# A change to a kernel

A Trainium2 kernel in Tile. Each change is traced through the code before it is run; then its result is given, and at the end why.

## The inputs

From the reference program:

~~~python
D_MODEL = 1024
BATCH = 1
SEQ = 1024
DEPTH = 1
CHUNK = 64
W_LRU = D_MODEL
LRU_HEADS = 16
LRU_HEAD_DIM = W_LRU // LRU_HEADS
CONV_WIDTH = 4
LRU_C = 8.0
W_POOL = D_MODEL
POOL_WINDOWS = (2, 4, 8, 16)
POOL_GROUPS = len(POOL_WINDOWS)
POOL_GROUP_DIM = W_POOL // POOL_GROUPS
LN_EPS = 1e-5
DEEPNORM_ALPHA = (2.0 * DEPTH) ** 0.25
DEEPNORM_BETA = (8.0 * DEPTH) ** -0.25
IN_WIDTH = 2 * W_LRU + 2 * W_POOL + 2 * D_MODEL
kernel_name = "hybrid_rglru_multiscale_pool_gated"
_drawn_inputs = setup_inputs
def setup_inputs(seed: int = 0) -> dict:
    key = jax.random.key(seed)
    ks = jax.random.split(key, 20)
    f32 = jnp.float32
    x = jax.random.normal(ks[0], (BATCH, SEQ, D_MODEL), f32)
    w_in = jax.random.normal(ks[1], (DEPTH, D_MODEL, IN_WIDTH), f32) * D_MODEL ** -0.5
    b_in = 0.01 * jax.random.normal(ks[2], (DEPTH, IN_WIDTH), f32)
    conv_w = jax.random.normal(ks[3], (DEPTH, CONV_WIDTH, W_LRU), f32) * CONV_WIDTH ** -0.5
    conv_b = 0.01 * jax.random.normal(ks[4], (DEPTH, W_LRU), f32)
    w_rgate = jax.random.normal(ks[5], (DEPTH, LRU_HEADS, LRU_HEAD_DIM, LRU_HEAD_DIM), f32) * LRU_HEAD_DIM ** -0.5
    b_rgate = 0.01 * jax.random.normal(ks[6], (DEPTH, W_LRU), f32)
    w_igate = jax.random.normal(ks[7], (DEPTH, LRU_HEADS, LRU_HEAD_DIM, LRU_HEAD_DIM), f32) * LRU_HEAD_DIM ** -0.5
    b_igate = 0.01 * jax.random.normal(ks[8], (DEPTH, W_LRU), f32)
    a_c = jax.random.uniform(ks[9], (DEPTH, W_LRU), f32, 0.9, 0.999)
    sig = a_c ** (1.0 / LRU_C)
    lru_lambda = jnp.log(sig) - jnp.log1p(-sig)
    w_pool = jax.random.normal(ks[10], (DEPTH, POOL_GROUPS, POOL_GROUP_DIM, POOL_GROUP_DIM), f32) * POOL_GROUP_DIM ** -0.5
    b_pool = 0.01 * jax.random.normal(ks[11], (DEPTH, W_POOL), f32)
    pool_scale = 1.0 + 0.1 * jax.random.normal(ks[12], (DEPTH, W_POOL), f32)
    w_proj_a = jax.random.normal(ks[13], (DEPTH, W_LRU, D_MODEL), f32) * (W_LRU ** -0.5 * DEEPNORM_BETA)
    w_proj_b = jax.random.normal(ks[14], (DEPTH, W_POOL, D_MODEL), f32) * (W_POOL ** -0.5 * DEEPNORM_BETA)
    w_out = jax.random.normal(ks[15], (DEPTH, D_MODEL, D_MODEL), f32) * (D_MODEL ** -0.5 * DEEPNORM_BETA)
    b_out = 0.01 * jax.random.normal(ks[16], (DEPTH, D_MODEL), f32)
    ln_gain = 1.0 + 0.02 * jax.random.normal(ks[17], (DEPTH, D_MODEL), f32)
    ln_bias = 0.02 * jax.random.normal(ks[18], (DEPTH, D_MODEL), f32)
    return {"x": x, "w_in": w_in, "b_in": b_in, "conv_w": conv_w, "conv_b": conv_b,
            "w_rgate": w_rgate, "b_rgate": b_rgate, "w_igate": w_igate, "b_igate": b_igate,
            "lru_lambda": lru_lambda, "w_pool": w_pool, "b_pool": b_pool, "pool_scale": pool_scale,
            "w_proj_a": w_proj_a, "w_proj_b": w_proj_b, "w_out": w_out, "b_out": b_out,
            "ln_gain": ln_gain, "ln_bias": ln_bias}
def setup_inputs(seed=0):
    import zlib
    import numpy as np
    out = dict(_drawn_inputs(seed))
    spreads = {}
    factors = {'b_in': 8.0,
     'conv_b': 8.0,
     'w_rgate': 2.686,
     'b_rgate': 200.0,
     'b_igate': 200.0,
     'b_pool': 8.0,
     'pool_scale': 6.966,
     'b_out': 6.838,
     'ln_gain': 23.812,
     'ln_bias': 24.028}
    for name, (base, spread) in spreads.items():
        noise = np.random.default_rng([zlib.crc32(name.encode()), seed]).standard_normal(out[name].shape)
        drawn = base * np.exp(spread * noise) if base else spread * noise
        out[name] = __import__('jax').numpy.asarray(drawn.astype(out[name].dtype))
    for name, factor in factors.items():
        out[name] = (out[name] * factor).astype(out[name].dtype)
    return out
~~~

## The kernel

This version passes the check below. Parts that the changes do not touch are left out, as marked.

~~~python
import re
from contextlib import ExitStack, contextmanager
import numpy as np
from numpy.lib.stride_tricks import as_strided
import concourse.bass as bass
import concourse.tile as tile
from concourse import mybir
from concourse._compat import with_exitstack
F32 = mybir.dt.float32
F32R = mybir.dt.float32r
AF = mybir.ActivationFunctionType
ALU = mybir.AluOpType
P = 128
S = 1024
D = 1024
NK = D // P
H = 512
ALPHA = 2.0 ** 0.25
LRU_C = 8.0
EPS = 1e-5
WINDOWS = (2, 4, 8, 16)
PAD = 16
WARM = 8
NW = 10
NR = 4
NWORK = 10
BANDWIDTH = 270e3
LATEST = 40.0
SWITCH = 4.0
HOLD = 0.3
AHEAD_OF = {"k": 6, "e": 2, "gr": 1, "x": 2}
C_BIN = 0
C_CONVB = 48
C_CONVW = 56
C_BR = 88
C_BI = 96
C_LAM = 104
C_BP = 112
C_PS = 120
NPC = 128
class Ref:
    def __init__(self, tile_, v, chain=()):
        self.tile, self.v, self.chain = tile_, v, chain
    @property
    def shape(self):
        return self.v.shape
    def _view(self, v, name, *a, **k):
        return Ref(self.tile, v, self.chain + ((name, a, k),))
    def __getitem__(self, key):
        return self._view(self.v[key], "__getitem__", key)
    def bitcast(self, dt):
        return self._view(self.v, "bitcast", dt)
    def unsqueeze(self, i):
        return self._view(np.expand_dims(self.v, i), "unsqueeze", i)
    def to_broadcast(self, shape):
        return self._view(np.broadcast_to(self.v, shape), "to_broadcast", shape)
    def rearrange(self, pattern, **sizes):
        left, right = ([[n for n in re.findall(r"\w+", t)] for t in re.findall(r"\([^)]*\)|\w+", side)]
                       for side in pattern.split("->"))
        dims = {}
        for names, n, st in zip(left, self.v.shape, self.v.strides):
            known = 1
            for m in names:
                known *= sizes.get(m, 1)
            for m in reversed(names):
                dims[m] = (sizes.get(m, n // known), st)
                st *= dims[m][0]
        shape, strides = [], []
        for names in right:
            for a, b in zip(names, names[1:]):
                assert dims[a][1] == dims[b][0] * dims[b][1], pattern
            n = 1
            for m in names:
                n *= dims[m][0]
            shape.append(n)
            strides.append(dims[names[-1]][1])
        off = self.offset()
        v = as_strided(as_strided(Ref.base, (off + 1,), (1,))[off:], shape, strides)
        return self._view(v, "rearrange", pattern, **sizes)
    base = np.zeros(1, np.int8)
    def offset(self):
        return self.v.__array_interface__["data"][0] - Ref.base.__array_interface__["data"][0]
    def region(self):
        f = self.tile.width
        r0, c0 = divmod(self.offset(), f)
        rn, cn = 0, 0
        for n, st in zip(self.v.shape, self.v.strides):
            if st >= f:
                rn += (n - 1) * (st // f)
            else:
                cn += (n - 1) * st
        return r0, r0 + rn, c0, c0 + cn
    def place(self):
        t = self.tile.placed()
        for name, a, k in self.chain:
            t = getattr(t, name)(*a, **k)
        return t
class Slot:
    def __init__(self, pool, shape, dt, tag, name):
        self.pool, self.args, self.tag, self.name = pool, (list(shape), dt), tag, name
        self.width = shape[-1] if pool.dram else int(np.prod(shape[1:]))
        self.rows = int(np.prod(shape)) // self.width
        self.real, self.users, self.writes, self.reads = None, [], [], []
        self.where, self.left, self.end = None, 0, 0.0
    def placed(self):
        if self.real is None:
            self.real = self.pool.real.tile(*self.args, tag=self.tag or self.name, name=self.name)
        return self.real
class Pool:
    def __init__(self, real, bufs, dram):
        self.real, self.bufs, self.dram = real, bufs, dram
        self.tags = {}
    def tile(self, shape, dt, tag=None, name=None):
        t = Slot(self, shape, dt, tag, name)
        strides = np.cumprod([1] + list(shape[:0:-1]))[::-1]
        return Ref(t, as_strided(Ref.base, shape, strides))
class Task:
    __slots__ = ("i", "eng", "op", "args", "kw", "outs", "ins", "deps", "users", "time", "wait", "table", "due",
                 "start", "end", "left", "ready", "chain", "dma", "new")
class Plan:
    TABLES = {AF.Sigmoid: {"sig"}, AF.Tanh: {"sig", "exp", "silu"}, AF.Exp: {"exp"}, AF.Sqrt: {"sqrt"}, AF.Silu: {"silu"}}
    def __init__(self, tc):
        self.tc, self.tasks, self.chained, self.last = tc, [], [set()], {}
        for name, eng in (("tensor", "PE"), ("vector", "DVE"), ("scalar", "ACT"), ("gpsimd", "POOL"), ("sync", "SP")):
            setattr(self, name, Engine(self, name, eng))
    @contextmanager
    def in_order(self, *engines):
        self.chained.append(set(engines))
        yield
        self.chained.pop()
    def add(self, name, eng, op, args, kw):
        t = Task()
        t.i, t.eng, t.op, t.args, t.kw = len(self.tasks), eng, (name, op), args, kw
        refs = [a for a in list(args) + list(kw.values()) if isinstance(a, Ref)]
        out = args[0]
        t.outs = [out] if isinstance(out, Ref) else []
        t.ins = refs[1:] if t.outs else refs
        t.deps, t.users, t.new = set(), [], []
        add = kw.get("accum_op") is not None or (op == "matmul" and not kw.get("start"))
        for refs, write in ((t.ins, False), (t.outs, True)):
            for r in refs:
                s = r.tile
                if t.i not in s.users[-1:]:
                    s.users.append(t.i)
                a0, a1, b0, b1 = g = r.region()
                for old in ((s.writes, s.reads) if write else (s.writes,)):
                    for (c0, c1, d0, d1), j in old:
                        if j != t.i and c0 <= a1 and a0 <= c1 and d0 <= b1 and b0 <= d1:
                            t.deps.add(j)
                if write:
                    for old in (s.writes, s.reads):
                        old[:] = [x for x in old if not (a0 <= x[0][0] and x[0][1] <= a1 and b0 <= x[0][2] and x[0][3] <= b1)]
                (s.writes if write else s.reads).append((g, t.i))
                if write and s.where is None and len(s.users) == 1:
                    t.new.append(s)
        t.chain = self.last.get(eng) if eng in ("PE", "POOL") or any(eng in c for c in self.chained) else None
        self.last[eng] = t.i
        self.cost(t, add)
        self.tasks.append(t)
    def cost(self, t, add):
        name, op = t.op
        out = t.args[0]
        n = int(np.prod(out.shape[1:])) if op != "dma_start" else 0
        t.table, t.dma = None, 0.0
        if op == "dma_start":
            src = t.args[1]
            size = 4 * int(np.prod(out.shape))
            both = isinstance(out, Ref) and out.tile.pool.dram and not (isinstance(src, Ref) and not src.tile.pool.dram)
            t.dma = size * (2 if both else 1) / BANDWIDTH
            t.time = 1.05 if t.eng == "POOL" else 0.07
            t.wait = t.time + 1.6 + t.dma
        elif t.eng == "PE":
            rows = t.args[1].shape[0]
            t.time = (n / 2400 + 0.0134) * (0.5 if rows < P else 1.0)
            t.wait = t.time + 0.2
        elif t.eng == "ACT":
            func = t.args[2] if op == "activation" else None
            t.table = self.TABLES.get(func)
            t.time = 0.105 + n * 0.00093 if op == "activation" and func is not AF.Identity else 0.12 + n * 0.00083
            t.wait = t.time + 0.14
        elif t.eng == "DVE":
            if op == "tensor_tensor_scan":
                t.time = 0.06 + n * 0.0021
            elif op in ("tensor_scalar", "memset"):
                t.time = 0.07 + n * (0.00076 if out.tile.name.startswith("xc") else 0.00054)
            elif op == "bn_stats":
                t.time = 0.56
            elif op == "scalar_tensor_tensor" and isinstance(t.args[2], Ref) and n == S:
                t.time = 1.30
            else:
                t.time = 0.065 + n * 0.001045
            t.wait = t.time + 0.14
        else:
            t.time = 0.15 + n * 0.002
            t.wait = t.time + 0.1
    def order(self):
        T = self.tasks
        for t in T:
            for j in t.deps:
                T[j].users.append(t.i)
        clock, pos = 1.5, []
        ideal = {}
        for t in T:
            if t.eng == "PE":
                ideal[t.i] = clock
                clock += t.time
            pos.append(clock)
        for t in reversed(T):
            t.due = ideal.get(t.i, pos[t.i] + LATEST)
            for u in t.users:
                t.due = min(t.due, T[u].due - t.wait)
        tags = {}
        for t in T:
            t.left, t.ready, t.start = len(t.deps), 0.0, None
            for s in t.new:
                s.left = len(s.users)
                if s.tag and not s.pool.dram:
                    tags.setdefault(s.tag, ([0.0] * s.pool.bufs, []))[1].append(s)
        free = {e: 0.0 for e in ("PE", "DVE", "ACT", "POOL", "SP")}
        waiting = {e: [] for e in free}
        pe = [t for t in T if t.eng == "PE"]
        state = {"table": None, "bw": 0.0, "pe": 0}
        def slots(t, now, commit=False):
            when = now
            for s in t.new:
                if s.tag and not s.pool.dram:
                    times, queue = tags[s.tag]
                    ahead = queue.index(s)
                    if ahead >= AHEAD_OF.get(s.tag, 1) or len(times) <= ahead:
                        return None
                    when = max(when, sorted(times)[ahead])
                    if commit:
                        queue.remove(s)
                        times.remove(max((x for x in times if x <= now), default=min(times)))
            return when
        def begin(t, now):
            slots(t, now, True)
            if t.table and state["table"] not in t.table:
                now += 1.29
                state["table"] = min(t.table)
            t.start = now
            free[t.eng] = now + t.time
            if t.dma:
                state["bw"] = max(now + t.time + 1.2, state["bw"]) + t.dma
                t.end = state["bw"] + 0.4
            else:
                t.end = now + t.wait
            for u in t.users:
                u = T[u]
                u.left -= 1
                u.ready = max(u.ready, t.end)
                if u.left == 0 and u.eng != "PE":
                    waiting[u.eng].append(u)
            for r in {x.tile: x for x in t.outs + t.ins}:
                r.left -= 1
                r.end = max(r.end, t.end)
                if r.left == 0 and r.tag and not r.pool.dram:
                    tags[r.tag][0].append(r.end)
        for t in T:
            if t.left == 0 and t.eng != "PE":
                waiting[t.eng].append(t)
        now, done = 0.0, 0
        while done < len(T):
            moved = True
            while moved:
                moved = False
                while state["pe"] < len(pe) and pe[state["pe"]].left == 0:
                    t = pe[state["pe"]]
                    when = slots(t, max(free["PE"], t.ready))
                    if when is None:
                        break
                    begin(t, when)
                    state["pe"] += 1
                    done += 1
                    moved = True
                for e in ("ACT", "DVE", "SP", "POOL"):
                    if free[e] > now:
                        continue
                    can, soon = [], []
                    for t in waiting[e]:
                        if t.chain is not None and T[t.chain].start is None:
                            continue
                        when = slots(t, max(now, t.ready))
                        if when is None:
                            continue
                        if when <= now:
                            can.append(t)
                        elif when < now + 3.0:
                            soon.append((when, t))
                    if e == "ACT":
                        key = lambda t: (t.due + (SWITCH if t.table and state["table"] not in t.table else 0.0), t.i)
                    else:
                        key = lambda t: (t.due, t.i)
                    for t in sorted(can, key=key):
                        end = now + t.time + (1.29 if t.table and state["table"] not in t.table else 0.0)
# ... lines 296 to 310 left out
            if done < len(T):
                if not times:
                    raise RuntimeError("stuck at %.1f: %s" % (now, [(t.op, t.args[0].tile.name if isinstance(t.args[0], Ref) else "", t.i) for e in waiting for t in waiting[e]][:20] + [[(k, len(v[0]), [s.name for s in v[1][:3]]) for k, v in tags.items()], T[pe[state["pe"]].i].args[0].tile.name]))
                now = min(times)
        return sorted(T, key=lambda t: (t.start, t.i))
    def emit(self):
        order = self.order()
        nc = self.tc.nc
        with self.tc.manual_schedule():
            for t in order:
                a = [x.place() if isinstance(x, Ref) else x for x in t.args]
                k = {n: x.place() if isinstance(x, Ref) else x for n, x in t.kw.items()}
                getattr(getattr(nc, t.op[0]), t.op[1])(*a, **k)
class Engine:
    def __init__(self, plan, name, eng):
        self.plan, self.name, self.eng = plan, name, eng
    def __getattr__(self, op):
        return lambda *a, **k: self.plan.add(self.name, self.eng, op, a, k)
@with_exitstack
def layer_kernel(ctx: ExitStack, tc: tile.TileContext, xq, x, w_in, par, wg, w_pool, wpa, wpb, w_out, rows, out):
    nc = Plan(tc)
    def pool(name, bufs, space=None):
        kw = {} if space is None else {"space": space}
        return Pool(ctx.enter_context(tc.tile_pool(name=name, bufs=bufs, **kw)), bufs, space is bass.MemoryType.DRAM)
# ... lines 335 to 337 left out
    rpool = pool("rpool", NR)
    kpool = pool("kpool", NWORK)
# ... lines 340 to 342 left out
    dram = pool("dram", 8, bass.MemoryType.DRAM)
    def xt(name, dt=F32R, shape=(P, 2, H)):
        return xpool.tile(list(shape), dt, tag="x", name=name)
    def wt(name, dt=F32R, shape=(P, 2, H)):
        return wpool.tile(list(shape), dt, tag="w", name=name)
    def rt(name, dt=F32, shape=(P, 2, H)):
        return rpool.tile(list(shape), dt, tag="r", name=name)
    def kt(name, dt=F32, w=S):
        return kpool.tile([P, w], dt, tag="k", name=name)
    def et(name):
        return epool.tile([P, H], F32, tag="e", name=name)
    def bank(name):
        return psum.tile([P, H], F32, tag="ps", name=name)
    HALF = [slice(0, H), slice(H, S)]
    V, A = nc.vector, nc.scalar
    par_sb = const.tile([P, NPC], F32, name="par_sb")
    def pcol(base, c):
        return par_sb[:, base + c:base + c + 1]
    def split(raw, hi, lo):
        A.copy(hi, raw)
        V.tensor_tensor(lo, raw, hi.bitcast(F32), ALU.subtract)
    def passes(ps, w, m, first, last):
        (wh, wl), (mh, ml) = w, m
        for i, (a, b) in enumerate(((wh, mh), (wh, ml), (wl, mh))):
            nc.tensor.matmul(ps, a, b, start=first and i == 0, stop=last and i == 2, skip_group_check=True)
    KQ = 4
    class Weights:
        def __init__(self, name, w1, w2):
            self.name, self.out, self.tiles = name, {}, {}
            self.ra, self.rb = rt(f"ra_{name}"), rt(f"rb_{name}")
            nc.sync.dma_start(self.ra, w1)
            nc.sync.dma_start(self.rb, w2)
        def pair(self, tag, js):
            hi, lo = self.tiles[tag] = wt(f"{tag}h_{self.name}"), wt(f"{tag}l_{self.name}")
            for i, j in enumerate(js):
                self.out[j] = (hi[:, i, :], lo[:, i, :])
            return hi, lo
        def split(self, tag, raw, js):
            split(raw, *self.pair(tag, js))
        def sums75(self, t=None):
            self.sb = self.rb if t is None else t
            V.tensor_tensor(self.sb[:, 1, :], self.rb[:, 0, :], self.rb[:, 1, :], ALU.add)
            V.tensor_tensor(self.sb[:, 0, :], self.ra[:, 0, :], self.rb[:, 0, :], ALU.add)
        def sums63(self, t=None):
            self.sa = self.ra if t is None else t
            V.tensor_tensor(self.sa[:, 0, :], self.sb[:, 1, :], self.ra[:, 0, :], ALU.add)
            V.tensor_tensor(self.sa[:, 1, :], self.sa[:, 0, :], self.ra[:, 1, :], ALU.add)
        def split4(self):
            hl = wt(f"wd_{self.name}")
            split(self.rb[:, 1, :], hl[:, 0, :], hl[:, 1, :])
            self.out[4] = (hl[:, 0, :], hl[:, 1, :])
# ... lines 394 to 407 left out
    def product(ps, w, X, j, first, last):
        for q in range(KQ):
            sl = slice(q * P, (q + 1) * P)
            passes(ps, (w[j][0][:, sl], w[j][1][:, sl]), X[j][q], first and q == 0, last and q == KQ - 1)
    class Group:
        def __init__(self, name, w, X, *takes):
            self.name, self.w, self.X, self.takes = name, w, X, takes
        def mul(self, ps, j, first, last):
            product(ps, self.w, self.X, j, first, last)
        def copied(self, n, ps):
            t = et(f"{n}_{self.name}")
            A.copy(t, ps)
            return t
        def take(self, i, *args):
            self.takes[i](*args)
        def m1(self):
            self.a = bank(f"a_{self.name}")
            self.mul(self.a, 1, True, False)
            self.t1 = self.copied("m1", self.a)
        def m2(self):
            e = bank(f"e_{self.name}")
            self.mul(e, 2, True, True)
            self.take(0, e, self.t1)
        def m6(self):
            self.mul(self.a, 6, False, False)
            self.u2 = self.copied("u2", self.a)
        def m7(self):
            self.c = bank(f"c_{self.name}")
            self.mul(self.c, 7, True, False)
            self.t7 = self.copied("m7", self.c)
        def m5(self):
            self.mul(self.a, 5, False, False)
            self.take(3, self.a, self.t7)
        def m4(self):
            self.mul(self.c, 4, False, True)
            self.take(2, self.c, self.u2)
        def m3(self):
            self.mul(self.a, 3, False, True)
            self.take(1, self.a)
        def sums(self, between):
            self.m7()
            between()
            self.a = bank(f"a_{self.name}")
            self.mul(self.a, 6, True, False)
            self.u2 = self.copied("u2", self.a)
            self.m4()
            self.m5()
        def rest1(self):
            b = bank(f"b_{self.name}")
            self.mul(b, 1, True, True)
            self.t1 = self.copied("m1", b)
            self.takes[4](self.t1)
        def rest3(self):
            self.mul(self.a, 3, False, True)
            self.take(1, self.a, self.t1)
    XA, ZA, XB, ZB, GA, GB = (8 * i for i in range(6))
    order = [("G", 0)]
    for c in range(6):
        order += [("A", c), ("G", c + 1)]
    order += [("A", 6), ("G", 7), ("A", 7)] + [("B", c) for c in range(NK)]
    def blocks_of(kind, c):
        if kind == "A":
            return XA + c, ZA + c
        if kind == "B":
            return XB + c, ZB + c
        sec = GA if c < 4 else GB
        return sec + c % 4, sec + c % 4 + 4
    def weights_steps(i):
        kind, c = order[i]
        n1, n2 = blocks_of(kind, c)
        return Weights(f"{kind}{c}", w_in[n1], w_in[n2])
    def load_group(i):
        w = weights_steps(i)
        for js in ("4", "75", "63 apart", "12") if i >= len(order) - 2 else ("12", "4", "75", "63"):
            w.step(js)
        return w.out
    gw = {}
    def load_g(c):
        raw = gpool.tile([P, P], F32, tag="gr", name=f"gr{c}")
        hi = gpool.tile([P, P], F32R, tag="gh", name=f"gh{c}")
        lo = gpool.tile([P, P], F32R, tag="gl", name=f"gl{c}")
        nc.sync.dma_start(raw, wg[c])
        split(raw, hi, lo)
        gw[c] = hi, lo
    HEAD = [slice(0, 64), slice(64, 128)]
    LO, HI = HEAD
    sc_a = const.tile([P, 8], F32, name="sc_a")
    sc_t = const.tile([P, 8], F32, name="sc_t")
    nps = const.tile([P, 8], F32, name="nps")
    def both(t, m1):
        for sl in HALF:
            V.tensor_tensor(t[:, sl], t[:, sl], m1, ALU.add)
    y_d = {n: dram.tile([NK, P, S], F32, tag=f"y{n}", name=f"y{n}") for n in "ab"}
    def negative(c):
        return HALF[1 if c < KQ else 0]
    def store_y(n, c, y):
        nc.gpsimd.dma_start(y_d[n][c], y)
    jobs = []
    pace = const.tile([P, 32], F32, name="pace")
    paced = const.tile([P, 32], F32, name="paced")
    def run_jobs(n, i=None, t=None):
        if jobs and i is not None:
            A.copy(pace[:, i:i + 1], t[:, 0:1])
            nc.gpsimd.tensor_copy(paced[:, i:i + 1], pace[:, i:i + 1])
        for _ in range(min(n, len(jobs))):
            jobs.pop(0)()
    def add_to(t, u):
        nc.gpsimd.dma_start(t, u, accum_op=ALU.add, max_dma_last_dim=2048)
    def summed(name, *terms):
        t = dram.tile([KQ, P, H], F32, tag=name, name=name)
        jobs.append(lambda: nc.gpsimd.dma_start(t, terms[0]))
        for u in terms[1:]:
            jobs.append(lambda: add_to(t, u))
        return t
    def weight_sums(n, w):
        a11, a12, a21, a22 = (w[KQ * i:KQ * i + KQ, :, KQ * k:KQ * k + KQ, :].rearrange("n p k m -> n p (k m)")
                              for i in range(2) for k in range(2))
        p1 = summed(f"p1{n}", a21, a22)
        p3 = summed(f"p3{n}", a11, a21)
        p2 = summed(f"p2{n}", a11, p1)
        src["w", n] = {1: a11, 2: a12, 4: a22, 5: p1, 6: p2, 7: p3, 3: summed(f"p4{n}", a12, p2)}
    def input_sums1(n):
        b11, b12 = (y_d[n][0:KQ, :, sl] for sl in HALF)
        t1 = summed(f"t1{n}", b11, b12)
        src["x", n] = {1: b11, 5: t1, 7: summed(f"t3{n}", b12), 6: summed(f"t2{n}", t1), 4: summed(f"t4{n}", t1)}
    def input_sums2(n):
        b21, b22 = (y_d[n][KQ:, :, sl] for sl in HALF)
        for j, u in ((6, b22), (7, b22), (4, b22), (4, b21)):
            jobs.append(lambda j=j, u=u: add_to(src["x", n][j], u))
        src["x", n].update({2: b21, 3: b22})
    src = {}
# ... lines 539 to 541 left out
        def c11(ps, m1):
            V.scalar_tensor_tensor(xp[:, 3:3 + H], ps, pcol(C_BIN + XA, c), m1, ALU.add, ALU.add)
        def c12(ps, rest=None):
            if rest is None:
                A.activation(xp[:, 3 + H:], ps, AF.Identity, bias=pcol(C_BIN + XA, c))
            else:
                V.scalar_tensor_tensor(xp[:, 3 + H:], ps, pcol(C_BIN + XA, c), rest, ALU.add, ALU.add)
        def c21(ps, u2):
            V.tensor_tensor(zt[:, HALF[0]], ps, u2, ALU.add)
        def c22(ps, m7):
            V.tensor_tensor(zt[:, HALF[1]], ps, m7, ALU.add)
        def c2(m1):
            both(zt, m1)
        return (xp, zt), (c11, c12, c21, c22, c2)
    def a_front(c, xp, zt):
        xc = kt(f"xc{c}")
        V.tensor_scalar(xc, xp[:, 0:S], pcol(C_CONVW, 4 * c), pcol(C_CONVB, c), ALU.mult, ALU.add)
        for j in range(1, 4):
            V.scalar_tensor_tensor(xc, xp[:, j:j + S], pcol(C_CONVW, 4 * c + j), xc, ALU.mult, ALU.add)
        xh, xl = kt(f"xch{c}", F32R), kt(f"xcl{c}", F32R)
        split(xc, xh, xl)
        A.activation(zt, zt, AF.Silu, bias=pcol(C_BIN + ZA, c), scale=-1.0)
        return xc, xh, xl
# ... lines 565 to 578 left out
        A.activation(a, r, AF.Exp, scale=sc_a[:, c:c + 1])
        t = r
        A.activation(t, r, AF.Tanh, scale=sc_t[:, c:c + 1])
# ... lines 582 to 596 left out
    sg_d = {sec: dram.tile([NK, P, S], F32, tag=f"sg{sec}", name=f"sg{sec}") for sec in (GA, GB)}
    def g_outputs(sec, d):
        t = [kt(f"sg{sec}_{d + 4 * i}") for i in range(2)]
        def done(i, h, src, scale):
            A.activation(t[i][:, HALF[h]], src, AF.Sigmoid, bias=pcol(C_BIN + sec, d + 4 * i), scale=scale)
        def c11(ps, m1):
            V.tensor_tensor(t[0][:, HALF[0]], ps, m1, ALU.add)
        def c12(ps, rest=None):
            if rest is not None:
                V.tensor_tensor(rest, ps, rest, ALU.add)
                ps = rest
            done(0, 1, ps, 1.0)
        def c21(ps, u2):
            V.tensor_tensor(t[1][:, HALF[0]], ps, u2, ALU.add)
        def c22(ps, m7):
            V.tensor_tensor(t[1][:, HALF[1]], ps, m7, ALU.add)
        def store(i):
            nc.gpsimd.dma_start(sg_d[sec][d + 4 * i], t[i])
        def finish():
            done(0, 0, t[0][:, HALF[0]], 1.0)
            store(0)
            A.activation(t[1], t[1], AF.Sigmoid, bias=pcol(C_BIN + sec, d + 4), scale=-1.0)
            store(1)
        def plain(i, ps):
            for h in range(2):
                done(i, h, ps[h], 1.0)
            store(i)
        def c2(m1):
            both(t[1], m1)
        finish.plain = plain
        return finish, (c11, c12, c21, c22, c2)
    rcnt = const.tile([P, PAD], F32, name="rcnt")
# ... lines 629 to 635 left out
        def c11(ps, m1):
            V.scalar_tensor_tensor(xp[:, PAD:PAD + H], ps, pcol(C_BIN + XB, c), m1, ALU.add, ALU.add)
        def c12(ps, rest=None):
            if rest is None:
                A.activation(xp[:, PAD + H:], ps, AF.Identity, bias=pcol(C_BIN + XB, c))
            else:
                V.scalar_tensor_tensor(xp[:, PAD + H:], ps, pcol(C_BIN + XB, c), rest, ALU.add, ALU.add)
        def c21(ps, u2):
            V.tensor_tensor(zt[:, HALF[0]], ps, u2, ALU.add)
        def c22(ps, m7):
            V.tensor_tensor(zt[:, HALF[1]], ps, m7, ALU.add)
        def c2(m1):
            both(zt, m1)
# ... lines 649 to 668 left out
        A.activation(zt, zt, AF.Silu, bias=pcol(C_BIN + ZB, c), scale=-1.0)
        szb[c] = zt
    wp = {}
    def load_wp(g):
        raw = epool.tile([P, 2, 2 * P], F32, tag="e", name=f"wpr{g}")
        hl = wt(f"wp{g}")
        nc.sync.dma_start(raw, w_pool[g].rearrange("(k p) d -> p k d", p=P))
        r2 = raw.rearrange("p k d -> p (k d)")
        split(r2, hl[:, 0, :], hl[:, 1, :])
        wp[g] = hl
    def b_pool(g):
        hl = wp[g]
        for m in range(2):
            c = 2 * g + m
            y = szb[c]
            for h in range(2):
                ps = bank(f"ps_pool{c}_{h}")
                for k in range(2):
                    sl = slice(k * 2 * P + m * P, k * 2 * P + (m + 1) * P)
                    mh, ml = mixed[2 * g + k]
                    passes(ps, (hl[:, 0, sl], hl[:, 1, sl]), (mh[:, HALF[h]], ml[:, HALF[h]]), k == 0, k == 1)
                V.scalar_tensor_tensor(y[:, HALF[h]], ps, pcol(C_BP, c), y[:, HALF[h]], ALU.add, ALU.mult)
            for sl in HALF:
                A.mul(y[:, sl], y[:, sl], nps[:, c:c + 1] if sl == negative(c) else pcol(C_PS, c))
            store_y("b", c, y)
        if g == 1:
            input_sums1("b")
# ... lines 696 to 709 left out
    def w0_part(t, n, a, b):
        return t[n].rearrange("p h (k m) -> p h k m", m=P)[:, :, a:b, :]
    def dma_w0(n, a, b):
        nc.sync.dma_start(w0_part(wr, n, a, b), w_in[first[n]].rearrange("p (h k) m -> p h k m", h=2)[:, :, a:b, :])
    def split_w0(n, a, b):
        split(*(w0_part(t, n, a, b) for t in (wr, wh, wl)))
    def dma_x(q, i, sl=slice(0, S)):
        nc.sync.dma_start(xr[q][i][:, sl], xq[q, i][:, sl])
    def quarter(q, kh, h):
        if kh == h:
            return x13[q][0][:, kh, :], x13[q][1][:, kh, :]
        t = x2[q] if kh else xb[q]
        return t[:, 0, :], t[:, 1, :]
    raws = {(0, 0): (0, 0), (1, 1): (0, 1), (0, 1): (1, 0), (1, 0): (1, 1)}
    def split_x(q, kh, h):
        i, p = raws[kh, h]
        split(xr[q][i][:, HALF[p]], *quarter(q, kh, h))
    ps0 = [[bank(f"ps_s{n}_{h}") for h in range(2)] for n in range(2)]
    def mm0(q, kh, h, n):
        sl = slice(q * P, (q + 1) * P)
        passes(ps0[n][h], (wh[n][:, kh, sl], wl[n][:, kh, sl]), quarter(q, kh, h),
               q == 0 and kh == h, q == KQ - 1 and kh != h)
# ... lines 732 to 745 left out
    X = {j: [None] * KQ for j in range(1, 8)}
# ... lines 747 to 755 left out
    def hi(raw, t):
        A.copy(t, raw)
    def lo(raw, t, u):
        V.tensor_tensor(u, raw, t.bitcast(F32), ALU.subtract)
    def sum57(q):
        t13[q] = xt(f"t13_{q}", F32)
        r = xr[q][0].rearrange("p (i s) -> p i s", i=2)
        V.tensor_tensor(t13[q], r, xr[q][1][:, HALF[0]].unsqueeze(1).to_broadcast((P, 2, H)), ALU.subtract)
    def hi57(q):
        hi(t13[q], x57[q][0])
    def lo57(q):
        lo(t13[q], *x57[q])
    def sum6(q):
        t24[q] = wt(f"t24_{q}", F32)
        V.scalar_tensor_tensor(t24[q][:, 0, :], t13[q][:, 0, :], -1.0, xr[q][0][:, HALF[1]], ALU.mult, ALU.subtract)
    def sum4(q):
        V.scalar_tensor_tensor(t24[q][:, 1, :], t24[q][:, 0, :], -1.0, xr[q][1][:, HALF[1]], ALU.mult, ALU.subtract)
    def hi64(q, i):
        hi(t24[q][:, i, :], x64[q][0][:, i, :])
    def lo64(q, i):
        lo(t24[q][:, i, :], *(t[:, i, :] for t in x64[q]))
# ... lines 777 to 789 left out
    def each(f, qs, *a):
        for q in qs:
            f(q, *a)
# ... lines 793 to 849 left out
    sp = const.tile([P, 8], F32, name="sp")
    y = const.tile([P, 8], F32, name="sp_y")
    z = const.tile([P, 8], F32, name="sp_z")
    z2 = const.tile([P, 8], F32, name="sp_z2")
    acc = const.tile([P, 8], F32, name="sp_acc")
    nl = const.tile([P, 8], F32, name="sp_nl")
# ... lines 856 to 872 left out
    prev_m3 = prev_end = None
    due, last, ends, W = {}, [], [], {}
    weight_sums("a", wpa)
    weight_sums("b", wpb)
    for i in range(1, len(order)):
        kind, c = order[i]
        if i + 1 < len(order):
            W[i + 1] = load_group(i + 1)
        if kind == "B" and c % 2 == 1:
            load_wp(c // 2)
        if i == 1:
            tiles = tiles0
        elif kind == "A":
            tiles, takes = a_outputs(c)
        elif kind == "B":
            tiles, takes = b_outputs(c)
        else:
            finish, takes = g_outputs(GA if c < 4 else GB, c % 4)
        if i > 1:
            g = Group(f"{kind}{c}", W.pop(i), X, *takes)
        def between():
            for f in due.pop(i, []):
                f()
            if prev_m3:
                prev_m3()
            if prev_end:
                prev_end()
        if i == 1:
            prev_m3 = None
        elif i >= len(order) - 2:
            g.sums(between)
            prev_m3 = None
            last.append(g)
        else:
            g.m1()
            g.m2()
            g.m7()
            between()
            g.m6()
            g.m4()
            g.m5()
            if kind == "B" and order[i - 1][0] == "A":
                for f in due.pop(i + 1, []):
                    f()
            prev_m3 = g.m3
        if i >= 2:
            run_jobs(1 if kind == "A" else 2, i, g.t7)
        if kind == "A":
            def prev_end(c=c, tiles=tiles, i=i):
                front = a_front(c, *tiles)
                due.setdefault(i + 2, []).append(lambda: a_gates(c, *front, tiles[1]))
        elif kind == "B":
            def prev_end(c=c, tiles=tiles, i=i):
                for _ in b_front(c, *tiles):
                    pass
                if c % 2 == 1:
                    due.setdefault(i + 2, []).append(lambda: b_pool(c // 2))
        else:
            prev_end = finish
        if i >= len(order) - 2:
            ends.append((c, *tiles))
            prev_end = None
    merge = ctx.enter_context(ExitStack())
    merge.enter_context(nc.in_order("DVE", "ACT", "SP"))
    steps = [("a", j) for j in (1, 2, 6, 5, 3, 7, 4)] + [("b", j) for j in (1, 2, 6, 7, 5, 4, 3)]
    KEEP = {"a": {6: 0, 5: 1}, "b": {6: 0, 7: 1}}
    ops, sgs = {}, {}
    def load(i, t):
        if i >= len(steps):
            return
        n, j = steps[i]
        for k in range(2):
            raw = (rt if t == "x" else wt)(f"{t}{n}{j}r{k}", F32)
            nc.sync.dma_start(raw, src[t, n][j][2 * k:2 * k + 2].rearrange("g p c -> p g c"))
            ops.setdefault(i, []).append((raw,))
    def cast(i, k):
        if i >= len(steps):
            return
        raw, = ops[i][k]
        high, low = ops[i][k] = [xt(f"o{p}{i}_{k}") for p in "hl"]
        if k >= 2 and steps[i][1] in (2, 6):
            A.mul(high, raw, -1.0)
            V.scalar_tensor_tensor(low, raw, -1.0, high.bitcast(F32), ALU.mult, ALU.subtract)
        else:
            split(raw, high, low)
    DONE = {("a", 2): (0, 0), ("a", 7): (KQ, 1), ("a", 4): (KQ, 0), ("a", 3): (0, 1),
            ("b", 2): (0, 0), ("b", 5): (KQ, 1), ("b", 4): (KQ, 0), ("b", 3): (0, 1)}
    def load_sg(i):
        if i >= len(steps) or steps[i] not in DONE:
            return
        n, j = steps[i]
        d, h = DONE[n, j]
        sgs[i] = []
        for k in range(2):
            t = xt(f"sgl{n}{j}_{k}", F32)
            nc.sync.dma_start(t, sg_d[GA if n == "a" else GB][d + 2 * k:d + 2 * k + 2, :, HALF[h]].rearrange("g p c -> p g c"))
            sgs[i] += [t[:, 0, :], t[:, 1, :]]
    sums, mh, ml = {}, {}, {}
    HOMES = {2: (kt, kt), 5: (kt, xt), 4: (xt, rt), 3: (xt, xt)}
    def of(t, d, h):
        return t[d // 2, h][:, d % 2, :]
    def split_m(j, d, h):
        if d % 2 == 0:
            for k, t in enumerate((mh, ml)):
                f = HOMES[j][k]
                t[d // 2, h] = f(f"m{k}{d}{h}", F32R) if f is not kt else f(f"m{k}{d}{h}", F32R).rearrange("p (g s) -> p g s", g=2)
        sign = 1.0 if d < KQ else -1.0
        A.mul(of(mh, d, h), of(sums, d, h), sign)
        V.scalar_tensor_tensor(of(ml, d, h), of(sums, d, h), sign, of(mh, d, h).bitcast(F32), ALU.mult, ALU.subtract)
    wo = {}
    raw_wo = {}
    def load_wo(e, p):
        raw_wo[e, p] = kt(f"wor{e}_{p}").rearrange("p (k n) -> p k n", k=2)
        nc.sync.dma_start(raw_wo[e, p], w_out[2 * p * P:2 * (p + 1) * P, e * H:(e + 1) * H].rearrange("(k p) n -> p k n", p=P))
    def cast_wo(e, p):
        h, l = ((wt if e == 0 else xt)(f"wo{t}{e}_{p}") for t in "hl")
        split(raw_wo.pop((e, p)), h, l)
        for k in range(2):
            wo[e, 2 * p + k] = (h[:, k, :], l[:, k, :])
    for i in range(2):
        for t in "xw":
            load(i, t)
    parts6 = [getattr(g, f) for f in ("rest1", "m2", "rest3") for g in last]
    for k, f in enumerate(parts6):
# ... lines 997 to 999 left out
    def fronts():
        for e in ends:
            yield from b_front(*e)
    pieces = fronts()
    CASTS = [("b", 1, 1), ("b", 1, 3), ("b", 6, 1), ("b", 7, 1)]
    now, later = [], []
    for i, (n, j) in enumerate(steps):
        load_sg(i + 1)
        load(i + 2, "x")
        if (n, j) == ("a", 7):
            b_pool(3)
            input_sums2("b")
            run_jobs(3)
        if j == 1:
            a, c, m1, um = [[None] * KQ for _ in range(4)]
        X_, W_ = ([(hi_[:, k, :], lo_[:, k, :]) for hi_, lo_ in ops[i][o:o + 2] for k in range(2)] for o in (0, 2))
        for g in range(KQ):
            if j == 1:
                a[g] = bank(f"pa_{n}{g}")
            elif j == 7:
                c[g] = bank(f"pc_{n}{g}")
            ps = a[g] if j in (1, 6, 5, 3) else c[g] if j != 2 else bank(f"pe_{n}{g}")
            for q in range(KQ):
                sl = slice(q * P, (q + 1) * P)
                passes(ps, (W_[g][0][:, sl], W_[g][1][:, sl]), X_[q],
                       j in (1, 2, 7) and q == 0, j in (2, 4, 3) and q == KQ - 1)
            cast(i + 1, g)
            if now:
                now.pop(0)()
            if i >= 2:
                next(pieces, None)
            if j == 1:
                m1[g] = et(f"m1_{n}{g}")
                A.copy(m1[g], ps)
            elif j in KEEP[n]:
                if j == 6:
                    um[g] = wt(f"um_{n}{g}", F32, (P, S)) if n == "a" else kt(f"um_{n}{g}")
                A.copy(um[g][:, HALF[KEEP[n][j]]], ps)
            if (n, j) in DONE:
# ... lines 1039 to 1049 left out
                else:
                    V.tensor_tensor(u, t, sgs[i][g], ALU.mult)
                    if j == 3:
                        V.tensor_tensor(of(sums, d, h), of(sums, d, h), u, ALU.add)
                        split_m(j, d, h)
                    else:
                        add_to(of(sums, d, h), u)
                        later.append(lambda j=j, d=d, h=h: split_m(j, d, h))
            if (n, j, g) in CASTS:
                cast_wo(0, CASTS.index((n, j, g)))
        load(i + 2, "w")
        if (n, j) in (("a", 4), ("b", 1)):
            for p in range(2):
                load_wo(0, p if n == "a" else p + 2)
        now, later = later, []
        if (n, j) == ("b", 2):
            run_jobs(1)
    merge.close()
    for p in range(KQ):
        load_wo(1, p)
# ... lines 1070 to 1077 left out
    for s in range(NK):
# ... lines 1079 to 1082 left out
        stats.append(const.tile([P, 4 if s == NK - 1 else 2, 6], F32, name=f"stats{s}"))
    eps = const.tile([P, 1], F32, name="eps")
    nc.gpsimd.memset(eps, EPS)
    def o_mm(ps, s, e, ks, sl=slice(0, H)):
        for k in ks:
            wh, wl = (w[:, sl] for w in wo[e, k])
            h, c = divmod(s * P, H)
            a, b = (of(t, k, h)[:, c:c + P] for t in (mh, ml))
            for i, (l, r) in enumerate(((a, wh), (a, wl), (b, wh))):
                nc.tensor.matmul(ps, l, r, start=(k == 0 and i == 0), stop=(k == NK - 1 and i == 2))
    def o_evac(ps, s, lo, hi):
        w = D // stats[s].shape[1]
        nc.vector.tensor_tensor(zt[s][:, lo:hi], ps, zt[s][:, lo:hi], ALU.add)
        for c in range(lo, hi, w):
            nc.vector.bn_stats(stats[s][:, c // w, :], zt[s][:, c:c + w])
    def o_norm(s):
        mv = const.tile([P, 2], F32, name=f"mv{s}")
        sd = const.tile([P, 1], F32, name=f"sd{s}")
        nc.vector.bn_aggr(mv, stats[s])
        nc.scalar.activation(sd, mv[:, 1:2], AF.Sqrt, bias=eps)
        sls = [slice(e * H, (e + 1) * H) for e in range(2)]
        for sl in sls:
            nc.vector.scalar_tensor_tensor(zt[s][:, sl], zt[s][:, sl], mv[:, 0:1], g_row[:, sl], ALU.subtract, ALU.mult)
        nc.vector.reciprocal(sd, sd)
        for sl in sls:
            nc.vector.scalar_tensor_tensor(zt[s][:, sl], zt[s][:, sl], sd, be_row[:, sl], ALU.mult, ALU.add)
            nc.sync.dma_start(out[s * P:(s + 1) * P, sl], zt[s][:, sl])
    for s in range(NK):
        ps = bank(f"ps_o{s}_0")
# ... lines 1112 to 1114 left out
        ps = bank(f"ps_o{s}_1")
# ... lines 1116 to 1120 left out
        ps = bank(f"ps_o{s}_1_{w.start}")[:, 0:H // 2]
# ... lines 1122 to 1125 left out
def kernel(x, w_in, b_in, conv_w, conv_b, w_rgate, b_rgate, w_igate, b_igate, lru_lambda, w_pool, b_pool,
# ... lines 1127 to 1132 left out
    def blocks(w):
        w = np.asarray(w)
        return np.ascontiguousarray(w.reshape(NK, P, -1, P).transpose(2, 1, 0, 3))
    def cols(v):
        return np.asarray(v).reshape(-1, P).T
# ... lines 1138 to 1165 left out
    args = [nc.dram_tensor(f"in_{n}", a.shape, mybir.dt.from_np(a.dtype), kind="ExternalInput").ap()
            for n, a in arrays.items()]
    o = nc.dram_tensor("out_0", (S, D), F32, kind="ExternalOutput")
# ... lines 1169 to 1173 left out
~~~

## The check

Each version is built for the chip and then run in the instruction-level simulator with its race detector on. The run must end, and the outputs must be finite and agree with the reference within bounds. A version can fail by a data race, a semaphore race, a deadlock, NaN or inf, wrong values, a read of memory that it has not written, or a refusal by the build. The simulator fills memory that was never written with NaN and refuses most reads of bytes that still belong to an earlier tile. Tile gives a tile its slot at its first write; tiles of one tag take their slots in the order in which the code first writes them, while other ready work may be reordered; a deadlock over slots is found when the kernel is built. The race detector takes semaphore waits and drains, with what follows from them, as order. Queue order serves between TensorE's matmuls and transposes, except in the row-tile case below; on another engine it does not order a compute instruction's write after an earlier compute instruction's read, whatever the distance. It also counts as data races, when nothing orders them, two engines on one PSUM bank and 32-partition quadrant, reads included; two matmuls from different row tiles of one tiling mode into one bank and quadrant; and two Pool instructions in which different Q7 cores both read or both write the same 16 partitions, the cores being counted from each operand's start partition. A wait on an engine's compute instruction covers its earlier compute instructions. Most reads of SBUF or PSUM bytes last written under another tensor's name are refused, padding included.

## Change 1, to the kernel above

~~~diff
--- before.py
+++ after.py
@@ -24,10 +24,12 @@
 NW = 10
 NR = 4
 NWORK = 10
-BANDWIDTH = 270e3
+BANDWIDTH = {"SP": 230e3, "POOL": 130e3}
 LATEST = 40.0
 SWITCH = 4.0
 HOLD = 0.3
+SHORT = ("ps", "e")
+SHORT_LATEST = 1.0
 AHEAD_OF = {"k": 6, "e": 2, "gr": 1, "x": 2}
 C_BIN = 0
 C_CONVB = 48
@@ -83,13 +85,15 @@
     def region(self):
         f = self.tile.width
         r0, c0 = divmod(self.offset(), f)
-        rn, cn = 0, 0
-        for n, st in zip(self.v.shape, self.v.strides):
+        rn, bits = 0, 1 << c0
+        for n, st in sorted(zip(self.v.shape, self.v.strides), key=lambda x: x[1]):
             if st >= f:
                 rn += (n - 1) * (st // f)
-            else:
-                cn += (n - 1) * st
-        return r0, r0 + rn, c0, c0 + cn
+            elif st and n > 1:
+                one, bits = bits, 0
+                for k in range(n):
+                    bits |= one << k * st
+        return r0, r0 + rn, bits
     def place(self):
         t = self.tile.placed()
         for name, a, k in self.chain:
@@ -142,14 +146,14 @@
                 s = r.tile
                 if t.i not in s.users[-1:]:
                     s.users.append(t.i)
-                a0, a1, b0, b1 = g = r.region()
+                a0, a1, b = g = r.region()
                 for old in ((s.writes, s.reads) if write else (s.writes,)):
-                    for (c0, c1, d0, d1), j in old:
-                        if j != t.i and c0 <= a1 and a0 <= c1 and d0 <= b1 and b0 <= d1:
+                    for (c0, c1, d), j in old:
+                        if j != t.i and c0 <= a1 and a0 <= c1 and d & b:
                             t.deps.add(j)
                 if write:
                     for old in (s.writes, s.reads):
-                        old[:] = [x for x in old if not (a0 <= x[0][0] and x[0][1] <= a1 and b0 <= x[0][2] and x[0][3] <= b1)]
+                        old[:] = [x for x in old if not (a0 <= x[0][0] and x[0][1] <= a1 and x[0][2] & b == x[0][2])]
                 (s.writes if write else s.reads).append((g, t.i))
                 if write and s.where is None and len(s.users) == 1:
                     t.new.append(s)
@@ -163,12 +167,10 @@
         n = int(np.prod(out.shape[1:])) if op != "dma_start" else 0
         t.table, t.dma = None, 0.0
         if op == "dma_start":
-            src = t.args[1]
             size = 4 * int(np.prod(out.shape))
-            both = isinstance(out, Ref) and out.tile.pool.dram and not (isinstance(src, Ref) and not src.tile.pool.dram)
-            t.dma = size * (2 if both else 1) / BANDWIDTH
+            t.dma = size / BANDWIDTH[t.eng]
             t.time = 1.05 if t.eng == "POOL" else 0.07
-            t.wait = t.time + 1.6 + t.dma
+            t.wait = t.time + 1.9 + t.dma
         elif t.eng == "PE":
             rows = t.args[1].shape[0]
             t.time = (n / 2400 + 0.0134) * (0.5 if rows < P else 1.0)
@@ -206,7 +208,8 @@
                 clock += t.time
             pos.append(clock)
         for t in reversed(T):
-            t.due = ideal.get(t.i, pos[t.i] + LATEST)
+            short = t.eng != "PE" and any(r.tile.tag in SHORT for r in t.ins)
+            t.due = ideal.get(t.i, pos[t.i] + (SHORT_LATEST if short else LATEST))
             for u in t.users:
                 t.due = min(t.due, T[u].due - t.wait)
         tags = {}
@@ -219,7 +222,7 @@
         free = {e: 0.0 for e in ("PE", "DVE", "ACT", "POOL", "SP")}
         waiting = {e: [] for e in free}
         pe = [t for t in T if t.eng == "PE"]
-        state = {"table": None, "bw": 0.0, "pe": 0}
+        state = {"table": None, "SP": 0.0, "POOL": 0.0, "pe": 0}
         def slots(t, now, commit=False):
             when = now
             for s in t.new:
@@ -241,14 +244,14 @@
             t.start = now
             free[t.eng] = now + t.time
             if t.dma:
-                state["bw"] = max(now + t.time + 1.2, state["bw"]) + t.dma
-                t.end = state["bw"] + 0.4
+                state[t.eng] = max(now + t.time + 1.2, state[t.eng]) + t.dma
+                t.end = state[t.eng] + 0.7
             else:
                 t.end = now + t.wait
             for u in t.users:
                 u = T[u]
                 u.left -= 1
-                u.ready = max(u.ready, t.end)
+                u.ready = max(u.ready, now + t.time if u.eng == t.eng and not t.dma else t.end)
                 if u.left == 0 and u.eng != "PE":
                     waiting[u.eng].append(u)
             for r in {x.tile: x for x in t.outs + t.ins}:
@@ -911,9 +914,6 @@
             g.m6()
             g.m4()
             g.m5()
-            if kind == "B" and order[i - 1][0] == "A":
-                for f in due.pop(i + 1, []):
-                    f()
             prev_m3 = g.m3
         if i >= 2:
             run_jobs(1 if kind == "A" else 2, i, g.t7)
@@ -933,7 +933,6 @@
             ends.append((c, *tiles))
             prev_end = None
     merge = ctx.enter_context(ExitStack())
-    merge.enter_context(nc.in_order("DVE", "ACT", "SP"))
     steps = [("a", j) for j in (1, 2, 6, 5, 3, 7, 4)] + [("b", j) for j in (1, 2, 6, 7, 5, 4, 3)]
     KEEP = {"a": {6: 0, 5: 1}, "b": {6: 0, 7: 1}}
     ops, sgs = {}, {}
@@ -1006,6 +1005,7 @@
     for i, (n, j) in enumerate(steps):
         load_sg(i + 1)
         load(i + 2, "x")
+        load(i + 2, "w")
         if (n, j) == ("a", 7):
             b_pool(3)
             input_sums2("b")
@@ -1057,7 +1057,6 @@
                         later.append(lambda j=j, d=d, h=h: split_m(j, d, h))
             if (n, j, g) in CASTS:
                 cast_wo(0, CASTS.index((n, j, g)))
-        load(i + 2, "w")
         if (n, j) in (("a", 4), ("b", 1)):
             for p in range(2):
                 load_wo(0, p if n == "a" else p + 2)
~~~

### Trace

1. Hunks in order.
- `BANDWIDTH` becomes a table per engine; `SHORT`, `SHORT_LATEST` are added. Cost model only.
- `region()` returns rows plus a bitmask of columns instead of a bounding box. It touches every planner dependency.
- `add()` tests overlap and coverage with the masks.
- `cost()` for DMA: no doubling for DRAM to DRAM, wait 1.9.
- `order()`: readers of tags "ps" and "e" get an earlier due time; DMA clocks are per engine; a same-engine user is ready at `now + t.time`.
- The early `due.pop(i + 1, [])` at the first B group is removed. It moves `a_gates(7)`, tags "k" and "ps".
- `in_order("DVE", "ACT", "SP")` is removed from the merge phase.
- `load(i + 2, "w")` moves from the bottom of the step to the top: tag "w", and reads of the `src["w", n]` DRAM tiles.

2. What the planner decides. `emit()` replays tasks under `manual_schedule()`, sorted by `(t.start, t.i)`. No semaphore is written by hand; Tile derives waits from the emitted order. A missing planner edge could therefore show as a read emitted before its write. A bad order of first writes would show as a slot deadlock. No new instruction or operand is added, and no pool changes size.

3. Is the mask exact? `t[:, 1, :]` of a (128, 2, 512) tile: width 1024, `c0` = 512, dims sorted by stride are (512, 1), (128, 1024). Bits 512..1023, rows 0..127. Correct. `w0_part(t, n, 0, 2)`: strides 1, 128, 512 give columns 0..255 and 512..767, exact where the box gave 0..767. A broadcast dim has `st` = 0 and is skipped. For `y_d[n][0:KQ, :, HALF[1]]`: width 1024, `c0` = 512, rows 0 to 3·128 + 127 = 511. Rows remain a range, and pruning needs `x[0][2] & b == x[0][2]`; in Python `&` binds tighter than `==`, so this is true coverage. The old box pruned more than this. Every true overlap keeps its edge.

4. Does a reader still sort after its writer? `u.ready` is at least `now + t.time`, with `now` equal to `t.start` after any table switch. Non-PE tasks begin only at `when <= now`; PE tasks begin no earlier than `max(free["PE"], t.ready)`. So the start of a user exceeds the start of its producer. `BANDWIDTH[t.eng]`: every printed `dma_start` is on `nc.sync` or `nc.gpsimd`, so the key exists. Lines 296 to 310 of `order` are left out; they are not traced.

5. Accumulating DMAs. `add_to(t, u)` writes all of `t`, so `add()` links it to the previous writer and readers of `t`. POOL tasks stay chained by `eng in ("PE", "POOL")`. The Trainium skill, "DMA: Bandwidth & Descriptors", states that one queue does not order two DMAs; the order here comes from Tile's wait on the same DRAM tile, which the emitted order preserves.

6. Removed early pop. `order` has ("G",7) at 14, ("A",7) at 15, ("B",0) at 16, ("B",7) at 23. `prev_end` of A7 runs in `between()` at i = 16 and files `a_gates(7)` under `due[17]`. It now runs in `between()` at i = 17, which pops `due[17]`. It is still traced once. Jobs: `weight_sums` queues 2 × 4 × 2 = 16. `run_jobs` for i = 2..15 offers seven G groups × 2 plus seven A groups × 1 = 21. `a_gates` is partly left out, including where `input_sums2("a")` is called. If it is there, its 4 jobs are queued at i = 17, and i = 17..23 offers 14 pops. `input_sums1("b")` comes at i = 21 (`b_pool(1)`, filed at c = 3, i = 19). It adds 2 + 1 + 1 + 1 = 5 jobs, with 6 pops left. The queue drains before the merge.

7. Moved `load(i + 2, "w")`: who wrote the source? `src["w", n]` entries 3, 5, 6, 7 are DRAM tiles whose jobs all ran by i = 15 (16 jobs, 21 pops). Entries 1, 2, 4 are inputs. `ops[i]` must list x raws at 0, 1 and w raws at 2, 3; `load(i + 2, "x")` still precedes it. `cast(i + 1, g)` reads `ops[i + 1]`, loaded a step earlier. Indices hold, including i = 12, 13, where `load` returns.

8. Tag "w" with 10 slots, first-write order. "w" is not in `AHEAD_OF`, so `ahead >= 1` blocks: tiles take slots strictly in trace order. At step i the raws of step i + 2 now queue before tiles made inside step i, while the raws of i + 1 are still live: 4 raws instead of 2.
- i = 2, ("a", 6): raws a5 (2), raws a3 (2), then `um_a0..3` (4), and `wp3` from i = 23, unread until `b_pool(3)`: 9. The a5 raws free at g = 2, 3.
- i = 3, 4: um 4, raws 4, `wp3`: 9.
- i = 5: raws b1 load with a4 raws, um 4, `wp3`: 9; `b_pool(3)` then frees `wp3`.
- i = 6: um 4 and raws 4, um freed once a4 consumes it.
- i = 7: raws b2, b6 (4), `cast_wo` twice gives 4: 8.
- i = 9: wo 4, raws b7, b5 4, then 2 more: 10, after b7 raw 2 is not yet cast at g = 1; exactly 10.
- i = 10: wo 6, raws b5 2, raws b4 2: 10; `cast_wo(0, 3)` at g = 1 wants 2 more.

9. Is i = 10 a cycle? The two wo tiles need the b5 raws freed. Those are freed by `cast(11, 2)` and `cast(11, 3)`, traced after `cast_wo`. Under `in_order` the ACT chain would have blocked there. With it removed, the casts may go first: they need only "x" slots and the loaded raws. Their x tiles queue behind `cast(11, 0..1)`, not behind a "w" tile. After both casts: wo 6 + b4 2 = 8, and the two new tiles fit, 10. At i = 11 the b3 raws need slots: wo 8 + b4 2 = 10. `cast(12, 2)` and `cast(12, 3)` free b4, needing only x slots, which steps 10 and 11 release on PE; those steps have their weights. The b3 raws then load. No cycle on the printed lines. The sizes of `xpool`, lines 997 to 999 and 1039 to 1049, and any "w" use in `b_front` are left out.

10. Does the planner's order satisfy Tile's slots? `slots()` commits only when `times` holds a freed slot, which is appended after the last user has begun, at `r.end`. A first writer therefore sorts after all users of the previous tenant, so the emitted list is feasible as a serial order. Removing chains only drops constraints. For "k" at i = 17, the A7 tiles live one group longer beside B0 and B1; `AHEAD_OF["k"] = 6` with `len(times) <= ahead` lets a later tile pass only if enough slots remain for the earlier ones. The exact count needs the omitted bodies.

11. PSUM. Without chaining, `A.copy(m1[g], ps)` could move against the next accumulation into `a[g]`. The later matmul writes the region the copy reads, so `s.reads` gives the edge. Coverage pruning drops the read only after that write has taken its dependency. ACT and DVE reads of one bank are serialised by Tile's bank tracking.

12. Weighing. Arithmetic, operands and space are unchanged, and the exact masks keep all true edges. The riskiest item is the moved `load(i + 2, "w")`, which brings tag "w" to 10 of 10 at steps 9 to 11. It is closed by the removal of `merge.enter_context(nc.in_order(...))`, which lets `cast(i + 1, g)` free raws first. The residual risk is a planner "stuck" error or slot deadlock from omitted tile uses. The version is expected to pass.

Verdict before the run: it passes the check (chance of passing: 66 in 100).

### Result

The version deadlocked.

~~~text
DeadlockException: Deadlock detected!
Tile rb_A3_1059 (needed by I-1060, InstDMACopy from kernel.py::326) is waiting for a slot of tag 'r' of pool 'rpool' (bufs=4); all of that tag's slots are held by ra_A2_681, ra_A3_987, ra_G3_853, rb_G3_875.
Tile sg32_6_995 (needed by I-996, InstTensorTensor from kernel.py::326) is waiting for a slot of tag 'k' of pool 'kpool' (bufs=10); all of that tag's slots are held by a0_839, i0_780, r0_766, sg32_1_583, sg32_2_899, sg32_5_663, xc1_943, xch1_981, z0_537, z1_836.
If the tiles on a line above must be live at the same time, raise bufs= for their tag or give some of them another tag.
  line 1168, in kernel: with tile.TileContext(nc, schedule_with_timeline_sim=True) as tc:
~~~

## Trying a fix

The second line is the root. `sg32_6_995` is first written by I-996; ten "k" tiles are held, all with numbers below 995, so the emitted order itself needs an eleventh slot. `sg32_6` is `t[1]` of group G2, written by halves: `c21` after `m4`, `c22` after `m5`. `add()` puts the tile in `t.new` of `c21` only, and the halves share no columns, so no edge joins them. While `c21` lacks a slot, `c22` can begin unchecked; I-996 is then `c22`. On the first line `rb_A3` lacks an "r" slot: `ra_A2`'s last users likely queue behind I-996. The earlier due time from `SHORT_LATEST`, with the new costs, likely exposed the old gap. A repair can keep every later write behind the slot-taking one; `add()` covers `zt`, `um`, `mh` and `ml` too.

~~~diff
--- before.py
+++ after.py
@@ -158,4 +158,6 @@
                 if write and s.where is None and len(s.users) == 1:
                     t.new.append(s)
+                elif write:
+                    t.deps.add(s.users[0])
         t.chain = self.last.get(eng) if eng in ("PE", "POOL") or any(eng in c for c in self.chained) else None
         self.last[eng] = t.i
~~~

Every later write now waits for the task that takes the tile's slot, so no tile is written uncounted and ten "k" slots bound the emitted order. The edges point backwards in the trace, so they form no cycle; readers follow through their writers. No tile is added. The risk is a changed plan: `c22` holds its bank until `c21` has a slot, and tag "w" is full near step ("b", 5), where the planner could report "stuck". Neither looks likely. Chance of passing: 77 in 100.

The patched version passed the check.

The passed check bears out that claim-first writes let the emitted order fit its slots; it does not confirm which edit of the change exposed the gap, nor a chip run. That `ra_A2`'s last users queue behind I-996 guessed at left-out lines. The message calls I-996 only an `InstTensorTensor`, which `c21` is as well, so it does not show that I-996 is `c22`; it does show a first write that the planner's count of ten missed. The patch cures the fault and keeps the change whole. It gives up letting a later part be written before the first-traced one, also on untagged and DRAM tiles, which need no claim.

## Why change 1 failed

Tile gives a slot at the first write that is emitted, whereas `if write and s.where is None and len(s.users) == 1` lets only the first traced access claim one, so an unordered second writer escapes `slots()`. Those lines also stand in the earlier kernel, where likewise no edge put `c21` ahead of `c22`. The edge to `s.users[0]` makes the claiming write also the first emitted.

On a chip. The build stops while the instructions are being ordered, so no program exists and nothing reaches a chip.

The trace in hindsight. Step 10 went wrong: "A first writer therefore sorts after all users of the previous tenant, so the emitted list is feasible as a serial order." It took the first traced writer for the first emitted one. Step 2 had named this failure class, and step 3 checked only that true overlaps keep their edges, not that disjoint parts of one tile need one.

"Removing chains only drops constraints" is true, but it does not make the removal safe. In the merge phase the chains kept trace order per engine, which covered the same gap for parts written by one engine; that is not the reported failure.

The counts of steps 6, 8 and 9 recount correctly as far as the printed lines show. Step 12 ranked tag "w" as the main risk, but the patched version keeps that moved load and passes. The deadlock is at G2 and A3, long before the merge. Step 12 also placed the residual slot risk in "omitted tile uses", while the claim rule, `c21` and `c22` are printed.

To carry over. When a change alters the costs, due times or dependencies of a planner that reorders instructions and counts pool slots itself, check every tile written in disjoint parts. A writer that no dependency puts after the write that claims the slot may be emitted first, so it must be subject to the slot count or be ordered after that write.
